# A change to a kernel

A Trainium2 kernel in raw Bass. Each change is traced through the code before it is run; then its result is given, and at the end why.

## The inputs

From the reference program:

~~~python
D_MODEL = 1024
BATCH = 1
SEQ = 512
DEPTH = 2
DEC_BATCH = 8
DEC_SEQ = 4
PAST_LEN = 1024
PAGE_SIZE = 128
R_HEADS = 4
R_DK = 128
R_DV = 256
R_CHUNK = 128
R_QK = R_HEADS * R_DK
R_V = R_HEADS * R_DV
M_HEADS = 8
M_DH = 64
M_W = M_HEADS * M_DH
M_BLOCK = 256
M_TOPK = 3
M_QBLOCK = 128
ROPE_THETA = 10000.0
D_FF = -(-8 * D_MODEL // (3 * 256)) * 256
IN_WIDTH = 2 * R_QK + 2 * R_V + 3 * M_W + 2 * D_MODEL
NORM_EPS = 1e-6
kernel_name = "hybrid_retention_moba_decoder_step"
_drawn_inputs = setup_inputs
def setup_inputs(seed: int = 0) -> dict:
    key = jax.random.key(seed)
    ks = jax.random.split(key, 18)
    f32 = jnp.float32
    n_pages = PAST_LEN // PAGE_SIZE
    n_pool = (DEC_BATCH * n_pages * 5) // 4
    def nrm(k, shape, scale):
        return jax.random.normal(k, shape, f32) * scale
    perm = jax.random.permutation(ks[5], n_pool)[: DEC_BATCH * n_pages]
    return {
        "x_prompt": nrm(ks[0], (BATCH, SEQ, D_MODEL), 1.0),
        "x_sample": nrm(ks[1], (DEC_BATCH, DEC_SEQ, D_MODEL), 1.0),
        "cache_k": nrm(ks[2], (DEPTH, n_pool, PAGE_SIZE, M_HEADS, M_DH), 1.0),
        "cache_v": nrm(ks[3], (DEPTH, n_pool, PAGE_SIZE, M_HEADS, M_DH), 1.0),
        "state_ret": nrm(ks[4], (DEPTH, DEC_BATCH, R_HEADS, R_DK, R_DV), 1.0),
        "page_table": perm.reshape(DEC_BATCH, n_pages).astype(jnp.int32),
        "g_mix": 1.0 + nrm(ks[6], (DEPTH, D_MODEL), 0.02),
        "w_in": nrm(ks[7], (DEPTH, D_MODEL, IN_WIDTH), D_MODEL ** -0.5),
        "w_br_ret": nrm(ks[8], (DEPTH, R_V, D_MODEL), R_V ** -0.5),
        "w_br_att": nrm(ks[9], (DEPTH, M_W, D_MODEL), M_W ** -0.5),
        "w_out": nrm(ks[10], (DEPTH, D_MODEL, D_MODEL), D_MODEL ** -0.5),
        "g_ffn": 1.0 + nrm(ks[11], (DEPTH, D_MODEL), 0.02),
        "w_gu": nrm(ks[12], (DEPTH, D_MODEL, 2 * D_FF), D_MODEL ** -0.5),
        "w_down": nrm(ks[13], (DEPTH, D_FF, D_MODEL), D_FF ** -0.5),
        "g_final": 1.0 + nrm(ks[14], (D_MODEL,), 0.02),
    }
def setup_inputs(seed=0):
    import zlib
    import numpy as np
    out = dict(_drawn_inputs(seed))
    spreads = {}
    factors = {'g_ffn': 2.758, 'g_final': 2.861}
    for name, (base, spread) in spreads.items():
        noise = np.random.default_rng([zlib.crc32(name.encode()), seed]).standard_normal(out[name].shape)
        drawn = base * np.exp(spread * noise) if base else spread * noise
        out[name] = __import__('jax').numpy.asarray(drawn.astype(out[name].dtype))
    for name, factor in factors.items():
        out[name] = (out[name] * factor).astype(out[name].dtype)
    return out
~~~

## The kernel

This version passes the check below. Parts that the changes do not touch are left out, as marked.

~~~python
from contextlib import ExitStack, contextmanager
import numpy as np
import concourse.bass as bass
from concourse import mybir
F32 = mybir.dt.float32
F32R = mybir.dt.float32r
I32 = mybir.dt.int32
ALU = mybir.AluOpType
ACT = mybir.ActivationFunctionType
AX = mybir.AxisListType.X
P = 128
D_MODEL, SEQ, DEPTH = 1024, 512, 2
# ... lines 13 to 17 left out
NS = DEC_B * DEC_L
N = SEQ + NS
HALF = N // 2
KT = D_MODEL // P
FT = D_FF // P
TT = SEQ // P + 1
ROWS = [P] * (TT - 1) + [NS]
# ... lines 25 to 29 left out
UC = 256
# ... lines 31 to 41 left out
U0, T0, _u, _t = {}, {}, 0, 1
for _n, _a, _b in PHASES:
    U0[_n], T0[_n] = _u, _t
    _u, _t = _u + _a, _t + _b
NU, NT = _u, _t - 1
NX = 4 * KT + FT
# ... lines 48 to 63 left out
def shape_constants():
# ... lines 65 to 90 left out
    ds = q[None, :] - q[:, None]
# ... lines 92 to 129 left out
def build(nc, x_prompt, x_sample, cache_k, cache_v, state_ret, page_table, g_mix, w_in, w_br_ret, w_br_att,
# ... lines 131 to 142 left out
    XT = at("XT", [P, KT, N])
    G1 = at("G1", [P, KT, N], F32, 16512)
    XN = XT[:, :, SEQ:N]
# ... lines 146 to 148 left out
    XH, XL = at("XH", [P, KT, N], F32R), at("XL", [P, KT, N], F32R)
    RAW = at("RAW", [P, 2, 8 * UC])
    WHOFF = top[0]
    WH, WL = at("WH", [P, 2, 8 * UC], F32R), at("WL", [P, 2, 8 * UC], F32R)
    FIX = at("FIX", [P, 2 * P])
    IDENT, ONES = FIX[:, 0:P], FIX[:, P:2 * P]
    STK = at("STK", [P, NS])[:]
    GT = at("GT", [P, 40])
# ... lines 157 to 162 left out
    SM = at("SM", [P, 96])
    RT, RTK, VAR = SM[:, 0:5], SM[:, 5:10], SM[:, 10:15]
    NM, RSUM, RINV = SM[:, 20:24], SM[:, 36:40], SM[:, 92:96]
    SSQ, RMS, RRS = SM[:, 24:28], SM[:, 28:32], SM[:, 32:36]
    BS, BM, PEN, BIAS, EQ = SM[:, 40:44], SM[:, 44:49], SM[:, 50:54], SM[:, 54:59], SM[:, 60:64]
    SUM0 = SM[:, 40:45]
# ... lines 169 to 197 left out
    GREG = R1 + 32 * N
# ... lines 199 to 227 left out
    XIN = at("XIN", [P, TT, D_MODEL], F32, GREG)
    GIN = at("GIN", [40, P], F32, GREG + TT * 4096)
    XSQ = at("XSQ", [P, TT, D_MODEL], F32, GREG + TT * 4096 + 512)
    YO = at("YO", [P, TT, D_MODEL], F32, GREG)
    GD = at("GD", [P, KT, P], F32, EAOFF)
    PS = ctx.enter_context(nc.psum_tensor("PS", [P, 8, 512], F32))
# ... lines 234 to 240 left out
    x_in = [sem("x_in0"), sem("x_in1"), sem("x_in2")]
    xs_in = sem("xs_in")
    cl_in = sem("cl_in")
    landed = [sem("landed0"), sem("landed1")]
    hi_ready, lo_ready, half_done = sem("hi_ready"), sem("lo_ready"), sem("half_done")
    tile_done, tile_free = sem("tile_done"), sem("tile_free")
    rot_free = sem("rot_free")
    dve_own = sem("dve_own")
    xt_done, xt_copied, g_ready, x_lo = sem("xt_done"), sem("xt_copied"), sem("g_ready"), sem("x_lo")
    sq_ready, sq_added, nsum, nvar, nrt, ndiag, nbc = (sem(s) for s in ("sq_ready", "sq_added", "nsum", "nvar", "nrt", "ndiag", "nbc"))
# ... lines 251 to 263 left out
    stk_ready, xs_kept, xn_ready, own_done, own_act, rs_done, rvs_ready = (
        sem(s) for s in ("stk_ready", "xs_kept", "xn_ready", "own_done", "own_act", "rs_done", "rvs_ready"))
# ... lines 266 to 274 left out
    sig_done, val_ready, hi_val = sem("sig_done"), sem("val_ready"), sem("hi_val")
# ... lines 276 to 283 left out
    def raw_chunks(j):
        return RAW[:, j, :].rearrange("p (q c) -> p q c", q=4)
# ... lines 286 to 300 left out
    def diag(t, row):
        a = t[:, 0, 0:4]
        return bass.AP(a.tensor, a.offset + 0, [list(a.ap[0]), [256, 4], [36, 8], [1, 4]])
# ... lines 304 to 307 left out
            used = [r % 2 == q % 2 for q in range(r)]
            return r % 2, PG[:, r % 2], sum(used), V_STEP // 2 + len(range(r % 2, V_STEP, 3))
        slot, before = (r - V_STEP) % 3, (r - V_STEP) // 3
        keys = V_STEP // 2 if slot < 2 else 0
        buf = PG[:, slot] if slot < 2 else PGE[:]
        return slot, buf, keys + before, keys + len(range(slot, V_STEP, 3))
    def row_bank(name, f):
        if name == "rqk" and f < 2:
            return 1, slice(f * UC, (f + 1) * UC)
# ... lines 317 to 323 stand in the diff
            u, i = divmod(r, TT - 1)
            out += [u * TT, u * TT + 1] if i == 0 else [u * TT + 1 + i]
        return out
    def filler(q):
        return q + 3 if q < N_PAGES else q + 5
    def out_bank(h):
        return PS[:, 5 + h // 2, (h % 2) * 256:(h % 2 + 1) * 256]
    def pages(eng, lay, seqs, arrived, between=None):
        for r in range(4 * N_PAGES):
# ... lines 333 to 335 left out
            for b in seqs:
# ... lines 337 to 345 left out
                src = (cache_k, cache_v)[r // (2 * N_PAGES)][bass.ds(lay, 1), bass.ds(page, 1)]
                eng.dma_start(buf[:, b, :], src.rearrange("o n p h d -> p (o n h d)")).then_inc(arrived[slot], 16)
    @block.sync
    def _(sp):
        sp.dma_start(FIX[:], consts_fixed).then_inc(consts_in, 16)
        for i, c in enumerate(X_PIECES):
            sp.dma_start(XIN[:, 0:TT - 1, c], x_prompt[0].rearrange("(t p) d -> p t d", p=P)[:, :, c]).then_inc(x_in[i], 16)
        sp.dma_start(PTAB[:], page_table.rearrange("b n -> (b n)").unsqueeze(0)).then_inc(ptab_in, 16)
        with sp.Fori(0, DEPTH) as lay:
            def unit(u, slot, parts):
                (hold if isinstance(u, int) else wait)(sp, lo_ready, lay * NU + u + 1)
                if isinstance(u, int) and 2 <= u < U0["br_att"] + 2:
                    hold(sp, tile_done, lay * NT + T0["mqk"] + (u - 2) * TT + {2: ORDERS["mqk"].index(TT - 1), U0["rqk"] + 2: ORDERS["rqk"].index(TT - 1)}.get(u, 0) + 1)
# ... lines 359 to 376 left out
            sp.dma_start(XTD.ap()[:, :, SEQ:N], XN).then_inc(xs_kept, 16)
            for j in range(2):
                full(U0["mqk"] + 2 + j, j, w_in, KT, C_MQ + (2 + j) * UC)
                if j == 0:
                    sp.dma_start(XTD.ap()[:, :, 0:SEQ], XT[:, :, 0:SEQ]).then_inc(xt_kept, 16)
# ... lines 382 to 426 left out
        sp.wait_ge(lo_ready, DEPTH * NU + 1)
# ... lines 428 to 439 left out
    def _(pool):
        pool.memset(MHALF, -0.5).then_inc(mhalf_set, 1)
        pool.wait_ge(mhalf_set, 1)
        pool.memset(SM[:, 89:90], 0.0).then_inc(tile_done, 1)
        pool.memset(SM[:, 87:88], 0.0).then_inc(tile_free, 3)
        pool.memset(SM[:, 88:89], 0.0).then_inc(rot_free, 2)
# ... lines 446 to 450 left out
        with pool.Fori(0, DEPTH) as lay:
# ... lines 452 to 459 left out
            pool.dma_start(k_sample[bass.ds(lay, 1)].rearrange("o b l h d -> (o b l) (h d)"), KSO).then_inc(kv_out, 16)
# ... lines 461 to 486 left out
            for k in range(KT):
                hold(pool, x_lo, lay * NX + X0["br_ret"] + k + 1)
                if k >= 4:
                    hold(pool, xt_back[k - 4], lay * 32 + 16)
                pool.dma_start(XT[:, k, :], XTD.ap()[:, k, :]).then_inc(xt_back[k % 4], 16)
            hold(pool, x_lo, lay * NX + X0["out"] + KT)
            hold(pool, xg_done, lay + 1)
            pool.dma_start(XTF.ap(), XT[:]).then_inc(xf_kept, 16)
            norm(2 * lay + 2)
            hold(pool, tile_done, lay * NT + T0["down"])
            hold(pool, xf_kept, lay * 16 + 16)
            pool.dma_start(XT[:], XTF.ap()).then_inc(xf_back, 16)
# ... lines 499 to 505 left out
    def _(pe):
        def square_sums(count, bank=4):
            pe.wait_ge(sq_added, 8 * count)
            for t in range(TT - 1):
                pe.matmul(PS[:, bank, t:t + 1], EB[:, 1, t * P:(t + 1) * P], ONES[:, 0:1], start=True, stop=True)
            for j in range(KG):
                last = pe.matmul(PS[NS * j:NS * j + NS, bank, TT - 1:TT], EB[:, 1, SEQ:N], ONES[:, 0:1],
                                 start=True, stop=True)
            last.then_inc(nsum, 1)
        def spread(count, banks):
            pe.wait_ge(ndiag, count)
            for t in range(TT - 1):
                pe.matmul(PS[:, banks[0], t * P:(t + 1) * P], ONES, DIAG[:, t, :], start=True, stop=True)
# ... lines 519 to 527 stand in the diff
            if m in (0, 2, 4):
                pe.wait_ge(x_in[m // 2], 16)
            if m == 2:
                pe.wait_ge(g_ready, 1)
            if m >= 4:
                pe.wait_ge(xt_copied, m - 3)
            for t, n in enumerate(ROWS):
                bank = (4 + 2 * m + (t == TT - 1)) % 8
                dst = PS[:, bank, t * P:(t + 1) * P] if t < TT - 1 else PS[:, bank, 0:NS]
                last = pe.transpose(dst, XIN[0:n, t, m * P:(m + 1) * P], IDENT[0:n, 0:n])
            last.then_inc(xt_done, 1)
        x, kk = (XH, XL), list(range(KT))
        with pe.Fori(0, DEPTH) as lay:
            def split_ready(u):
                pe.wait_ge(lo_ready, lay * NU + u + 1 + 2)
            def sample_part(u, bank, parts):
                raw = RAW[:, u % 2, :].rearrange("p (k c) -> p k c", c=UC)
                pe.wait_ge(xn_ready, lay + 1)
                for i in parts:
                    for j in range(KG):
# ... lines 548 to 553 stand in the diff
                wh = WH[:, u % 2, :].rearrange("p (k c) -> p k c", c=UC)
                wl = WL[:, u % 2, :].rearrange("p (k c) -> p k c", c=UC)
# ... lines 556 to 568 stand in the diff
                    last = pe.matmul(out, b, wh[:, k], start=False, stop=k == KT - 1)
                last.then_inc(tile_done, 1)
            def token_part(name, f, ks):
                u, t = row_tile(name, f)
                n = ROWS[t]
                wh = WH[:, u % 2, :].rearrange("p (k c) -> p k c", c=UC)
                wl = WL[:, u % 2, :].rearrange("p (k c) -> p k c", c=UC)
                bank, cols = row_bank(name, f)
                out = PS[0:n, bank, cols]
                if ks[0] == 0:
                    split_ready(U0[name] + u)
                    pe.wait_ge(tile_free, lay * NT + T0[name] + f + 1)
                if t == TT - 1:
                    last = sample_part(u, bank, (0, 1) if len(ks) == KT else (ks[0] // 4,))
                for k in ks if t < TT - 1 else ():
                    a, b = XH[:, k, t * P:t * P + n], XL[:, k, t * P:t * P + n]
                    pe.matmul(out, a, wh[:, k], start=k == 0, stop=False)
                    pe.matmul(out, a, wl[:, k], start=False, stop=False)
                    last = pe.matmul(out, b, wh[:, k], start=False, stop=k == KT - 1)
                if ks[-1] == KT - 1:
                    last.then_inc(tile_done, 1)
            def feature_tile(tile, pair, slot, cols, c0, kts, rhs, first=True, final=True, part=None,
                             depth=4):
                wh = WH[:, slot, 0:len(kts) * cols].rearrange("p (k c) -> p k c", c=cols)
                wl = WL[:, slot, 0:len(kts) * cols].rearrange("p (k c) -> p k c", c=cols)
                hi, lo = rhs
                if first:
                    pe.wait_ge(tile_free, lay * NT + tile + 3 - depth)
                for i, k in enumerate(kts):
                    if part is not None and k not in part:
                        continue
                    for a, w, x in ((0, wh, hi), (1, wh, lo), (2, wl, hi)):
# ... lines 601 to 606 left out
                if final:
                    last.then_inc(tile_done, 1)
                return last
            def unit2_late(u, slot, tile, rhs, x_at):
                split_ready(u)
                kk = range(KT)
                pe.wait_ge(x_lo, x_at - 2)
                feature_tile(tile, 2 * slot, slot, UC, 0, kk, rhs, final=False, part=kk[:6])
                feature_tile(tile + 1, 2 * slot + 1, slot, UC, P, kk, rhs, final=False, part=kk[:6])
                pe.wait_ge(x_lo, x_at)
                feature_tile(tile, 2 * slot, slot, UC, 0, kk, rhs, first=False, part=kk[6:])
                feature_tile(tile + 1, 2 * slot + 1, slot, UC, P, kk, rhs, first=False, part=kk[6:])
            def unit2(u, slot, tile, kts, rhs):
                split_ready(u)
                feature_tile(tile, 2 * slot, slot, UC, 0, kts, rhs)
                feature_tile(tile + 1, 2 * slot + 1, slot, UC, P, kts, rhs)
            def transposes(srcs, base, pairs, between):
                for j, src in enumerate(srcs):
                    if j >= 2:
                        done = tr_act if j % 2 == 0 else tr_dve
                        pe.wait_ge(done, lay * 8 + base // 2 + j // 2)
                    for t, n in enumerate(ROWS):
                        bank = pairs[j % 2][t == TT - 1]
                        if t < TT - 1:
                            pe.transpose(PS[:, bank, t * P:(t + 1) * P], src(t), IDENT)
                        else:
                            pe.matmul(PS[:, bank, 0:NS], src(t), STK, start=True, stop=True).then_inc(tr_done, 1)
                    between(j)
                if base:
# ... lines 636 to 645 stand in the diff
            def key_rows(h):
                return lambda t: RK[:, t, h * P:(h + 1) * P] if t < TT - 1 else RKP[:, h * P:(h + 1) * P]
            def sample_kv(j):
                if j == 3:
                    pe.wait_ge(tile_free, lay * NT + T0["rqk"] + 2)
                    pe.matmul(PS[0:NS, 0, :], STK, QK[:, TT - 1, 512:1024], start=True, stop=True).then_inc(own_done, 1)
                if j == 7:
                    pe.matmul(PS[0:NS, 1, :], STK, MVP, start=True, stop=True).then_inc(own_done, 1)
# ... lines 654 to 683 left out
            def attend(s):
# ... lines 685 to 690 left out
                elif t == 0:
                    pe.wait_ge(tile_free, lay * NT + T0["rqk"] + 4)
# ... lines 693 to 704 left out
            for s in range(16):
# ... lines 706 to 711 left out
                if s == 1:
                    pe.wait_ge(tile_free, lay * NT + T0["rqk"] + 3)
# ... lines 714 to 769 left out
            def turn_sample_probs(g):
# ... lines 771 to 776 left out
                pe.transpose(PS[0:NS, 2, 0:P], SP_[g][:, PAST:PAST + NS], IDENT).then_inc(pts_done, 1)
# ... lines 778 to 813 left out
            pe.wait_ge(tile_free, lay * NT + T0["br_att"] + 2)
# ... lines 815 to 908 left out
            pe.wait_ge(tile_free, lay * NT + T0["br_ret"] + 2)
            pe.wait_ge(ot_act, lay * 5 + 5)
            pe.wait_ge(ot_dve, lay * 5 + 5)
            pe.wait_ge(x_lo, lay * NX + X0["rg"] + KT)
# ... lines 913 to 935 left out
            def seven(f, j):
# ... lines 937 to 944 left out
                def product(q, w, bank, n, start=False):
                    if isinstance(f, int) and f == NC:
                        pe.wait_ge(q_lo, lay * 7 + n)
                    wh, wl = (v.rearrange("p (k c) -> p k c", c=P) for v in w)
# ... lines 949 to 957 left out
                pe.wait_ge(tile_free, lay * NT + 2 * f + T0["gu"])
# ... lines 959 to 964 left out
                pe.wait_ge(lo_ready, lay * NU + f + (U0["gu"] + 3))
# ... lines 966 to 969 left out
                product(Q22, t_chunk(t34, 1), a_bank, 7).then_inc(tile_done, 2)
# ... lines 971 to 977 left out
            def down_pair(i, depth):
                for m in range(2):
                    for j in range(2):
                        u, tile = U0["down"] + 4 * i + 2 * m + j, T0["down"] + 2 * i + m
                        split_ready(u)
                        pe.wait_ge(x_lo, lay * NX + (X0["gu"] + (FT // 2 if j == 0 else FT)))
# ... lines 984 to 990 left out
        pe.wait_ge(tile_free, DEPTH * NT + 3)
        pe.wait_ge(gd_ready, DEPTH)
        for t, n in enumerate(ROWS):
# ... lines 994 to 996 left out
            for m in range(KT):
                last = pe.matmul(PS[0:n, (0, 2, 6)[t % 3] + m // 4, (m % 4) * P:(m % 4 + 1) * P],
                                 XT[:, m, t * P:t * P + n], GD[:, m, :], start=True, stop=True)
            last.then_inc(tr_done, 1)
            if t == 1:
                square_sums(2 * DEPTH + 1)
    @block.scalar
    def _(act):
        def x_parts(m, gcol, ready, squared):
            hold(act, *ready)
            act.activation(XH[:, m, :], XT[:, m, :], ACT.Copy, scale=GT[:, gcol]).then_inc(hi_val, 1)
            hold(act, sq_added, squared)
            act.activation(EB[:, 0, :], XT[:, m, :], ACT.Square).then_inc(sq_ready, 1)
        act.dma_start(GIN[0:16, :], g_mix.rearrange("l (m p) -> (l m) p", p=P)).then_inc(g_in, 16)
        act.dma_start(GIN[16:32, :], g_ffn.rearrange("l (m p) -> (l m) p", p=P)).then_inc(g_in, 16)
        act.dma_start(GIN[32:40, :], g_final.rearrange("(m p) -> m p", p=P)).then_inc(g_in, 16)
        act.dma_start(XIN[0:NS, TT - 1, :], x_sample.rearrange("b l d -> (b l) d")).then_inc(xs_in, 16)
        act.wait_ge(dve_own, 1)
        act.activation(XSQ[NS:2 * NS, TT - 1, 0:1], SUM0[NS:2 * NS, 0:1], ACT.Copy)
        act.wait_ge(g_ready, 1)
        for m in range(KT):
# ... lines 1018 to 1033 stand in the diff
                            else lay * (NU * 16) + u * 16 + (32 - 16 * slot))
                act.wait_ge(*prev)
                act.activation(WH[:, slot, 0:n], RAW[:, slot, 0:n], ACT.Copy).then_inc(hi_ready, 1)
            def ahead(name, i, j, per, n=8 * UC):
                split(2 * i + (U0[name] + j + 1), (j + 1) % 2, n,
                      (tile_done, lay * NT + T0[name] + per * j + i * (2 * per)))
            def done(tile):
                act.wait_ge(tile_done, lay * NT + tile + 1)
            def value_tile(name, f, dst, bank):
                u, t = row_tile(name, f)
                act.wait_ge(tile_done, lay * NT + T0[name] + f + 1)
                act.activation(dst[:, u * UC:(u + 1) * UC], PS[:, bank, 0:UC],
                               ACT.Copy, scale=RT[:, t:t + 1]).then_inc(tile_free, 1)
            def to_rotate(f):
                u, t = row_tile("rqk", f)
                act.wait_ge(tile_done, lay * NT + T0["rqk"] + f + 1)
                act.wait_ge(rot_free, lay * 40 + 20 + f + 1)
                bank, cols = row_bank("rqk", f)
                act.activation(XS[:, f % 2, :], PS[:, bank, cols], ACT.Copy,
                               scale=(RT if u < 2 else RTK)[:, t:t + 1]).then_inc(tile_free, 1)
            for u in range(4):
                ahead("mqk", u // 2, u % 2, TT)
                if u == 0:
                    act.wait_ge(rt_ready, lay + 1)
                for f in range(u * TT, (u + 1) * TT):
                    t = row_tile("mqk", f)[1]
                    done(T0["mqk"] + f)
                    act.wait_ge(rot_free, lay * 40 + f + 1)
                    act.activation(XS[:, f % 2, :], PS[:, first_bank(f), 0:UC], ACT.Copy,
                                   scale=RT[:, t:t + 1]).then_inc(tile_free, 1)
# ... lines 1064 to 1090 left out
            for j, dst in enumerate((KSO, MVS[0:NS, :])):
                act.wait_ge(own_done, lay * 2 + j + 1)
                act.activation(dst, PS[0:NS, j, :], ACT.Copy).then_inc(own_act, 1)
            act.wait_ge(kp_out, lay * 16 + 16)
            def attended(hp):
                act.wait_ge(pv_done, lay * 4 + hp + 1)
                act.activation(MOH[:, hp, 0:SEQ], PS[:, hp % 2, :], ACT.Copy).then_inc(mo_hi, 1)
            exp(0)
            for s in range(16):
# ... lines 1100 to 1105 left out
                act.activation(PT[:, s % 2, :, 0:(t + 1) * P], PS[:, 6:8, 0:(t + 1) * P], ACT.Copy).then_inc(pt_evac, 1)
# ... lines 1107 to 1111 left out
            def exp_group(g):
# ... lines 1113 to 1119 left out
                act.activation(SP_[g][:, PAST:PAST + NS], PS[:, 7, g * NS:(g + 1) * NS], ACT.Exp,
                               bias=BIAS[:, 4:5], scale=M_SCALE, accum_out=ES[:, 4:5]).then_inc(e_done, 1)
            def keys_turned(q, seqs):
                for b in seqs:
# ... lines 1124 to 1126 left out
                    act.activation(KTT[q % 2][:, b, :, :], PS[:, (4 * q + b + 2) % 3, :].rearrange("p (k c) -> p k c", c=P),
                                   ACT.Copy).then_inc(kt_act, 1)
# ... lines 1129 to 1135 left out
            def attended_sample(g):
                act.wait_ge(mos_done, lay * 2 + g + 1)
                act.activation(MOH[:, :, SEQ + 16 * g:SEQ + 16 * (g + 1)],
                               PS[:, 5, g * 64:g * 64 + 64].rearrange("p (k c) -> p k c", c=16),
                               ACT.Copy).then_inc(mos_hi, 1)
# ... lines 1141 to 1160 left out
            def sample_value(f):
                h = f // TT
                act.wait_ge(tile_done, lay * NT + T0["rv"] + f + 1)
                act.activation(RVP[:, h // 2, h % 2 * UC:(h % 2 + 1) * UC], PS[:, row_bank("rv", f)[0], 0:UC],
                               ACT.Copy, scale=RT[:, TT - 1:TT]).then_inc(tile_free, 1)
# ... lines 1166 to 1185 left out
            for j in range(0, 8, 2):
                act.wait_ge(tr_done, lay * 16 + 8 + j + 1)
                act.activation(RTT[:, j, 0:SEQ], PS[:, 6, :], ACT.Copy)
                act.activation(RTT[:, j, SEQ:N], PS[:, 7, 0:NS], ACT.Copy).then_inc(tr_act, 1)
                if j == 4:
                    act.wait_ge(rs_done, lay + 1)
                    act.activation(RVS[:], PS[:, 1, 0:UC], ACT.Copy).then_inc(rvs_ready, 1)
            attended_sample(1)
            def square_out(c):
                act.wait_ge(o_done, lay * 4 + c + 1)
                for h in range(R_HEADS):
                    last = act.activation(ROT[:, 2 * h:2 * h + 2, c * P:(c + 1) * P],
                                          out_bank(h).rearrange("p (a c) -> p a c", a=2), ACT.Square,
                                          accum_out=SSQ[:, h:h + 1])
# ... lines 1200 to 1206 left out
            def out_turned(c):
                act.wait_ge(ot_done, lay * 5 + c + 1)
                act.activation(ROT[:, 0:4, c * P:(c + 1) * P], PS[:, 5, :].rearrange("p (k c) -> p k c", c=P),
                               ACT.Copy).then_inc(ot_act, 1)
            def sig(tile, dst, src, e):
                act.wait_ge(tile_free, lay * NT + tile + 3)
# ... lines 1213 to 1222 left out
            def gate_tile(k):
                sig(k + T0["rg"], k % 2, k % 2, k)
                act.wait_ge(val_ready, lay * NVAL + k + (V0N["rg"] + 1))
                act.activation(ROH[:, k, 0:SEQ], ROT[:, k, 0:SEQ], ACT.Copy).then_inc(hi_val, 1)
# ... lines 1227 to 1232 left out
            act.activation(QM[:, 1, :], PS[:, 5, 0:256], ACT.Square, accum_out=SSQ[:, 0:1]).then_inc(ssq_ready, 1)
            act.wait_ge(rms_ready, lay * 5 + 5)
            act.activation(QM[:, 0, :], PS[:, 5, 0:256], ACT.Copy, scale=RRS[:, 0:1]).then_inc(o_scaled, 1)
            ahead("br_ret", 0, 0, 2)
            act.wait_ge(ot_done, lay * 5 + 5)
            act.activation(ROT[:, 0:8:2, SEQ:N], PS[:, 4, 0:P].rearrange("p (h c) -> p h c", c=NS),
                           ACT.Copy).then_inc(ot_act, 1)
            act.wait_ge(rot_gated, lay + 1)
            act.activation(ROH[:, :, SEQ:N], ROT[:, :, SEQ:N], ACT.Copy).then_inc(hi_rot, 1)
            act.wait_ge(st_out, lay * 16 + 16)
            def branch_ret(i):
                for j in range(2):
                    if not (isinstance(i, int) and j == 0):
                        ahead("br_ret", i, j, 2)
                    for m in range(2):
                        if j == 0:
                            sig(4 * i + (T0["br_ret"] + m), m, m, 0)
                        else:
                            hold(act, val_ready, lay * NVAL + 2 * i + (V0N["br_ret"] + m + 1))
                            k = bass.ds(2 * i + m, 1)
                            act.activation(MH[:, k, :], G1[:, k, :], ACT.Copy).then_inc(hi_val, 1)
# ... lines 1254 to 1263 left out
            def gu(i, j):
                sig(4 * i + (2 * j + T0["gu"]), 0, 0, 0)
                hold(act, val_ready, lay * NVAL + 2 * i + (V0N["gu"] + j + 1))
                act.activation(AH[:, bass.ds(2 * i + j, 1), :], EA[:, 1:2, :], ACT.Copy).then_inc(hi_val, 1)
            def unit_done(f):
                act.wait_ge(tile_done, lay * NT + 2 * f + (T0["gu"] + 2))
            def quad_hi(n, q, src):
# ... lines 1271 to 1274 left out
                act.activation(q[0][:], src, ACT.Copy).then_inc(q_hi, 1)
            def a_high(f, j):
# ... lines 1277 to 1287 left out
                act.activation(a_part(f, j, 0), raw_chunks(j)[:, 1:4], ACT.Copy).then_inc(ha_ready, 1)
            def t12_high(f, j):
# ... lines 1290 to 1293 left out
                act.activation(t12(f, 0), raw_t12(j), ACT.Copy).then_inc(h12_ready, 1)
            def t34_high(f, j):
# ... lines 1296 to 1298 left out
                act.activation(t34(f, 0), raw_t34(j), ACT.Copy).then_inc(hi_ready, 1)
            def copy(f, dst, src, n):
                act.wait_ge(prod, lay * (6 * NSU) + 6 * (f - NC) + n)
                act.activation(dst, PS[:, src, 0:HALF], ACT.Copy).then_inc(copied, 1)
# ... lines 1303 to 1306 left out
            def hidden_high(f):
                hold(act, val_ready, lay * NVAL + f + (V0N["gu"] + 1))
                dst = HIDDEN_HI[f].unsqueeze(1) if isinstance(f, int) else AH[:, bass.ds(f, 1), :]
                act.activation(dst, EA[:, 1:2, :], ACT.Copy).then_inc(hi_val, 1)
# ... lines 1311 to 1381 left out
        for t, n in enumerate(ROWS):
            act.wait_ge(tr_done, DEPTH * 16 + t + 1)
            act.activation(YO[0:n, t, 0:512], PS[0:n, (0, 2, 6)[t % 3], :], ACT.Copy,
                           scale=RT[0:n, t:t + 1]).then_inc(y_act, 1)
    @block.vector
    def _(dve):
        own = Order(dve, dve_own)
# ... lines 1389 to 1392 left out
        def variance(count, bank=4):
            dve.wait_ge(nsum, count)
            dve.tensor_scalar(VAR, PS[:, bank, 0:TT], 1.0 / D_MODEL, EPS, ALU.mult, ALU.add).then_inc(nvar, 1)
        def spread_rt(count):
            dve.wait_ge(nrt, count)
            dve.tensor_tensor(DIAG, IDENT.unsqueeze(1).to_broadcast([P, TT, P]),
                              RT.unsqueeze(2).to_broadcast([P, TT, P]), ALU.mult).then_inc(ndiag, 1)
        def take_rt(count, banks):
            dve.wait_ge(nbc, count)
            dve.tensor_copy(RSTDB[:, 0:SEQ], PS[:, banks[0], :])
            dve.tensor_copy(RSTDB[:, SEQ:N], PS[:, banks[1], 0:NS]).then_inc(rt_taken, 1)
        def low_x(m, gcol, hi, squared):
            dve.wait_ge(hi_val, hi)
            dve.scalar_tensor_tensor(out=XL[:, m, :], in0=XT[:, m, :], scalar=GT[:, gcol],
                                     in1=XH[:, m, :].bitcast(F32), op0=ALU.mult, op1=ALU.subtract).then_inc(x_lo, 1)
            dve.wait_ge(sq_ready, squared + (TT + 1 - KT))
            dve.wait_ge(sq_added, squared)
            dve.tensor_tensor(EB[:, 1, :], EB[:, 1, :], EB[:, 0, :], ALU.add).then_inc(sq_added, 1)
        dve.memset(SM[:, 90:91], 0.0).then_inc(lo_ready, 2)
        own.mark(dve.memset(SUM0, 0.0))
        dve.wait_ge(consts_in, 16)
        dve.tensor_reduce(STK, IDENT.rearrange("p (j c) -> p c j", c=NS), AX, ALU.add).then_inc(stk_ready, 1)
        dve.wait_ge(xt_done, 1)
        dve.tensor_copy(GT[:], PS[:, 0, 0:40]).then_inc(g_ready, 1)
        dve.wait_ge(g_ready, 1)
# ... lines 1418 to 1435 stand in the diff
        last.then_inc(sq_added, KT)
        with dve.Fori(0, DEPTH) as lay:
            own.base, own.n, start = lay * LAYER_MARKS + own.n, 0, own.n
            def split(u, slot, n):
                dve.wait_ge(hi_ready, lay * NU + u + 1)
                dve.tensor_tensor(WL[:, slot, 0:n], RAW[:, slot, 0:n], WH[:, slot, 0:n].bitcast(F32),
                                  ALU.subtract).then_inc(lo_ready, 1)
            def half_split(u, slot, part):
                dve.wait_ge(hi_ready, lay * NU + u + 1)
                c = slice(part * 4 * UC, (part + 1) * 4 * UC)
                ins = dve.tensor_tensor(WL[:, slot, c], RAW[:, slot, c], WH[:, slot, c].bitcast(F32), ALU.subtract)
                if part == 1:
                    ins.then_inc(lo_ready, 1)
            def ahead(name, i, j, n=8 * UC):
                split(2 * i + (U0[name] + j + 1), (j + 1) % 2, n)
            def rotate(src, dst, cos, sin, n, heads, pairs, before):
                s = pairs(src)
                w = s[0].shape[-1]
                c = cos.unsqueeze(1).to_broadcast([n, heads, w])
                z = sin.unsqueeze(1).to_broadcast([n, heads, w])
# ... lines 1456 to 1461 left out
                own.mark(dve.tensor_tensor(b2, s[0], z, ALU.mult))
                own.wait()
                d = pairs(dst)
                dve.tensor_tensor(d[0], a1, a2, ALU.subtract)
                dve.tensor_tensor(d[1], b1, b2, ALU.add).then_inc(rot_free, 1)
            def rope_pairs(a):
                v = a.rearrange("p (h z w) -> p h z w", z=2, w=32)
                return v[:, :, 0, :], v[:, :, 1, :]
# ... lines 1470 to 1481 stand in the diff
                    dve.wait_ge(cl_in, lay * 16 + 16)
                for f in range(u * TT, (u + 1) * TT):
                    t = row_tile("mqk", f)[1]
                    dve.wait_ge(tile_free, lay * NT + T0["mqk"] + f + 3)
                    rotate(XS[:, f % 2, :], QK[:, t, u * UC:(u + 1) * UC], cl("cosm")[:, t * 32:(t + 1) * 32],
                           cl("sinm")[:, t * 32:(t + 1) * 32], P, 4, rope_pairs, lay * 40 + f + 2)
            for j in range(2):
                ahead("mv", 0, j)
# ... lines 1490 to 1503 left out
            def row_max(s):
# ... lines 1505 to 1507 left out
                own.mark(dve.tensor_tensor(d, d, cl("causal").unsqueeze(1).to_broadcast([P, 2, P]), ALU.add))
# ... lines 1509 to 1511 left out
            def attended(hp):
                dve.wait_ge(mo_hi, lay * 4 + hp + 1)
                dve.tensor_tensor(MOL[:, hp, 0:SEQ], PS[:, hp % 2, :], MOH[:, hp, 0:SEQ].bitcast(F32),
                                  ALU.subtract).then_inc(mo_lo, 1)
# ... lines 1516 to 1572 left out
            def attended_sample(g):
                dve.wait_ge(mos_hi, lay * 2 + g + 1)
                cols = slice(SEQ + 16 * g, SEQ + 16 * (g + 1))
                dve.tensor_tensor(MOL[:, :, cols], PS[:, 5, g * 64:g * 64 + 64].rearrange("p (k c) -> p k c", c=16),
                                  MOH[:, :, cols].bitcast(F32), ALU.subtract).then_inc(mos_lo, 1)
            def rotated(f):
                u, t = row_tile("rqk", f)
                dve.wait_ge(tile_free, lay * NT + T0["rqk"] + f + 3)
# ... lines 1581 to 1622 left out
            for j in range(1, 8, 2):
                dve.wait_ge(tr_done, lay * 16 + 8 + j + 1)
                dve.tensor_copy(RTT[:, j, 0:SEQ], PS[:, 2, :])
                dve.tensor_copy(RTT[:, j, SEQ:N], PS[:, 3, 0:NS]).then_inc(tr_dve, 1)
# ... lines 1627 to 1630 left out
            for t in range(TT - 1):
                k = RK[:, t, :].rearrange("p (h c) -> p h c", c=P)
                dve.tensor_tensor(k, k, cl("kdec").unsqueeze(2).to_broadcast([P, 4, P]), ALU.mult).then_inc(kd_ready, 1)
# ... lines 1634 to 1649 left out
            def done(tile):
                dve.wait_ge(tile_done, lay * NT + tile + 1)
            def scaled(tile, p, dst):
                done(tile)
                dve.tensor_tensor(halves(dst), pair[p], RB, ALU.mult).then_inc(tile_free, 1)
            def branch_att(c, m):
# ... lines 1656 to 1658 left out
                dve.tensor_tensor(halves(G1[:, 2 * c + m, :]), pair[0], halves(EB[:, m, :]), ALU.mult).then_inc(tile_free, 1)
# ... lines 1660 to 1694 left out
            dve.tensor_tensor(KM[:], RKS[:].unsqueeze(1).to_broadcast([P, DEC_B, P]),
                              cl("seqm").unsqueeze(2).to_broadcast([P, DEC_B, P]), ALU.mult).then_inc(km_ready, 1)
            def gate_scaled(k):
                done(k + T0["rg"])
                dve.tensor_tensor(halves(EA[:, k % 2, :]), pair[0], RB, ALU.mult).then_inc(tile_free, 1)
            def gated(k):
# ... lines 1701 to 1705 left out
                dve.tensor_tensor(ROT[:, k, 0:SEQ], EA[:, m, 0:SEQ], ROT[:, k, 0:SEQ], ALU.mult).then_inc(val_ready, 1)
            def low_gated(k):
                dve.wait_ge(hi_val, lay * NX + X0["rg"] + k + 1)
# ... lines 1709 to 1729 left out
            dve.tensor_copy(ROT[:, 1:8:2, SEQ:N], PS[:, 5, 0:P].rearrange("p (h c) -> p h c", c=NS)).then_inc(ot_dve, 1)
# ... lines 1731 to 1733 left out
            dve.tensor_tensor(ROT[:, :, SEQ:N], ROT[:, :, SEQ:N], SGATE[:], ALU.mult).then_inc(rot_gated, 1)
            dve.wait_ge(st_out, lay * 16 + 16)
            dve.wait_ge(hi_rot, lay + 1)
            dve.tensor_tensor(ROL[:, :, SEQ:N], ROT[:, :, SEQ:N], ROH[:, :, SEQ:N].bitcast(F32), ALU.subtract)\
                .then_inc(x_lo, KT)
            for b in range(4):
                dve.wait_ge(sn_out[b], lay * 32 + 32)
            dve.wait_ge(x_lo, lay * NX + X0["rg"] + KT)
            def branch_ret(i):
                for j in range(2):
                    if not (isinstance(i, int) and i == j == 0):
                        ahead("br_ret", i, j)
                    for m in range(2):
# ... lines 1747 to 1749 left out
                        else:
                            dve.wait_ge(sig_done, lay * NSIG + 2 * i + (S0N["br_ret"] + m + 1))
                            done(tile)
                            dve.tensor_tensor(halves(EA[:, m, :]), pair[2 + m], halves(EB[:, m, :]), ALU.mult)\
                                .then_inc(tile_free, 1)
# ... lines 1755 to 1758 left out
                            dve.tensor_tensor(ML[:, k, :], G1[:, k, :], MH[:, k, :].bitcast(F32),
                                              ALU.subtract).then_inc(x_lo, 1)
# ... lines 1761 to 1763 left out
            def residual(tile, p, k, gcol, hi, squared, back=None):
# ... lines 1765 to 1769 left out
                dve.tensor_tensor(v, v, pair[p], ALU.add).then_inc(tile_free, 1)
                dve.wait_ge(tile_free, lay * NT + tile + 3)
# ... lines 1772 to 1948 left out
~~~

## The check

Each version is built for the chip and then run in the instruction-level simulator with its race detector on. The run must end, and the outputs must be finite and agree with the reference within bounds. A version can fail by a data race, a semaphore race, a deadlock, NaN or inf, wrong values, a read of memory that it has not written, or a refusal by the build. The simulator fills memory that was never written with NaN and refuses most reads of bytes that still belong to an earlier tile.

## Change 1, to the kernel above

~~~diff
--- before.py
+++ after.py
@@ -317,7 +317,7 @@
         return (3, 6)[f % 2], slice(0, UC)
     X_PIECES = (slice(0, 256), slice(256, 512), slice(512, D_MODEL))
     def first_bank(f):
-        return (0, 2, 1, 3)[f % 4]
+        return {4: 5, 5: 7}.get(f, (0, 2, 1, 3)[f % 4])
     def value_tiles(g, p):
         step, out = g * N_PAGES + p, []
         for r in ((0, 1) if step == 0 else (step + 1,) if step + 1 < 4 * (TT - 1) else ()):
@@ -519,9 +519,13 @@
             pe.matmul(PS[:, banks[1], 0:NS], ONES[0:NS, :], DIAG[0:NS, TT - 1, 0:NS], start=True, stop=True)\
                 .then_inc(nbc, 1)
         pe.wait_ge(consts_in, 16)
+        for i in range(16):
+            pe.transpose(PS[:, 1, 0:P], IDENT, IDENT)
         pe.wait_ge(stk_ready, 1)
         pe.wait_ge(g_in, 48)
         pe.transpose(PS[:, 0, 0:40], GIN[:], IDENT[0:40, 0:40]).then_inc(xt_done, 1)
+        for i in range(18):
+            pe.transpose(PS[:, 1, 0:P], IDENT, IDENT)
         for m in range(KT):
             if m == 0:
                 pe.wait_ge(xs_in, 16)
@@ -548,6 +552,32 @@
                         last = pe.matmul(PS[NS * j:NS * j + NS, bank, 0:UC], XN[:, 2 * j + i, :], raw[:, 2 * j + i],
                                          start=i == 0, stop=i == 1)
                 return last
+            def first_tiles():
+                wh = WH[:, 0, :].rearrange("p (k c) -> p k c", c=UC)
+                wl = WL[:, 0, :].rearrange("p (k c) -> p k c", c=UC)
+                def rows_at(x, k, t):
+                    return x[:, k, t * P:(t + 1) * P]
+                def out(t):
+                    return PS[:, first_bank(t), 0:UC]
+                pe.wait_ge(hi_ready, lay * NU + 1)
+                pe.wait_ge(tile_free, lay * NT + T0["mqk"] + 2)
+                for k in kk:
+                    if k in (0, 6, 7):
+                        pe.wait_ge(hi_val, lay * NX + max(6, k + 1))
+                    for t in range(3):
+                        pe.matmul(out(t), rows_at(XH, k, t), wh[:, k], start=k == 0, stop=False)
+                for t in range(3):
+                    for k in kk:
+                        if t == 0:
+                            pe.wait_ge(x_lo, lay * NX + k + 1)
+                        pe.matmul(out(t), rows_at(XL, k, t), wh[:, k], start=False, stop=False)
+                split_ready(U0["mqk"])
+                for t in range(3):
+                    if t == 2:
+                        square_sums(2 * lay + 1)
+                    for k in kk:
+                        last = pe.matmul(out(t), rows_at(XH, k, t), wl[:, k], start=False, stop=k == KT - 1)
+                    last.then_inc(tile_done, 1)
             def first_tile(f):
                 u, t = row_tile("mqk", f)
                 n = ROWS[t]
@@ -556,13 +586,11 @@
                 out = PS[0:n, first_bank(f), 0:UC]
                 if f % TT == 0:
                     split_ready(U0["mqk"] + u)
-                pe.wait_ge(tile_free, lay * NT + T0["mqk"] + (max(2, f - 1) if f else 1))
+                pe.wait_ge(tile_free, lay * NT + T0["mqk"] + (f - 1 if f > 5 else 2))
                 if t == TT - 1:
                     sample_part(u, first_bank(f), (0, 1)).then_inc(tile_done, 1)
                     return
                 for k in kk:
-                    if f == 0 and k in (0, 6, 7):
-                        pe.wait_ge(x_lo, lay * NX + KT - {0: 2, 6: 1, 7: 0}[k])
                     a, b = XH[:, k, t * P:t * P + n], XL[:, k, t * P:t * P + n]
                     pe.matmul(out, a, wh[:, k], start=k == 0, stop=False)
                     pe.matmul(out, a, wl[:, k], start=False, stop=False)
@@ -636,10 +664,9 @@
                     to_columns(1)
                 pe.wait_ge(tr_act, lay * 8 + base // 2 + 4)
                 pe.wait_ge(tr_dve, lay * 8 + base // 2 + 4)
-            for f in range(6 * TT):
+            first_tiles()
+            for f in range(3, 6 * TT):
                 first_tile(f)
-                if f == 0:
-                    square_sums(2 * lay + 1)
             pe.wait_ge(rot_free, lay * 40 + 22)
             def rows_of(a, j):
                 return lambda t: a[:, t, j * P:(j + 1) * P]
@@ -1018,16 +1045,14 @@
             act.wait_ge(xt_copied, m + 1)
             hi_x = act.activation(XH[:, m, :], XT[:, m, :], ACT.Copy, scale=GT[:, m:m + 1])
             hi_x.then_inc(hi_val, 1)
-            if m >= 3:
-                n = ROWS[m - 3]
-                for h in range(3):
-                    act.wait_ge(x_in[h], 16)
-                act.wait_ge(xs_in, 16)
-                act.activation(XSQ[0:n, m - 3, :], XIN[0:n, m - 3, :], ACT.Square, accum_out=SUM0[0:n, m - 3:m - 2])\
-                    .then_inc(sq_ready, 1)
-            if m == 4:
+            if m == 5:
                 act.wait_ge(landed[0], 32)
                 act.activation(WH[:, 0, :], RAW[:, 0, :], ACT.Copy).then_inc(hi_ready, 1)
+        for h in range(3):
+            act.wait_ge(x_in[h], 16)
+        act.wait_ge(xs_in, 16)
+        for t, n in enumerate(ROWS):
+            act.activation(XSQ[0:n, t, :], XIN[0:n, t, :], ACT.Square, accum_out=SUM0[0:n, t:t + 1]).then_inc(sq_ready, 1)
         with act.Fori(0, DEPTH) as lay:
             def split(u, slot, n, prev):
                 act.wait_ge(landed[slot], (lay * NU // 2 + u // 2 + 1) * 32 if isinstance(u, int)
@@ -1418,18 +1443,16 @@
         own.wait()
         def input_tile(m):
             dve.wait_ge(xt_done, m + 2)
-            dve.tensor_copy(XT[:, m, 0:SEQ], PS[:, (4 + 2 * m) % 8, :])
-            dve.tensor_copy(XT[:, m, SEQ:N], PS[:, (5 + 2 * m) % 8, 0:NS]).then_inc(xt_copied, 1)
-        input_tile(0)
+            b = (4 + 2 * m) % 8
+            dve.tensor_copy(XT[:, m, :], PS[:, b:b + 2, :].rearrange("p a c -> p (a c)")[:, 0:N]).then_inc(xt_copied, 1)
         for m in range(KT):
-            if m + 1 < KT:
-                input_tile(m + 1)
+            input_tile(m)
+        for m in range(KT):
             dve.wait_ge(hi_val, m + 1)
             dve.scalar_tensor_tensor(out=XL[:, m, :], in0=XT[:, m, :], scalar=GT[:, m:m + 1],
                                      in1=XH[:, m, :].bitcast(F32), op0=ALU.mult, op1=ALU.subtract).then_inc(x_lo, 1)
-            if m == 5:
-                dve.wait_ge(hi_ready, 1)
-                dve.tensor_tensor(WL[:, 0, :], RAW[:, 0, :], WH[:, 0, :].bitcast(F32), ALU.subtract).then_inc(lo_ready, 1)
+        dve.wait_ge(hi_ready, 1)
+        dve.tensor_tensor(WL[:, 0, :], RAW[:, 0, :], WH[:, 0, :].bitcast(F32), ALU.subtract).then_inc(lo_ready, 1)
         dve.wait_ge(sq_ready, TT)
         for t, n in enumerate(ROWS):
             last = dve.tensor_scalar(EB[:, 1, t * P:t * P + n], IDENT[:, 0:n], SUM0[:, t:t + 1], None, ALU.mult)
@@ -1470,12 +1493,12 @@
             def retnet_pairs(a):
                 v = a.rearrange("p (h w z) -> p h w z", z=2, w=64)
                 return v[:, :, :, 0], v[:, :, :, 1]
+            dve.wait_ge(xs_kept, lay * 16 + 16)
+            dve.tensor_tensor(XN, XN, GT[:, bass.ds(lay * KT, KT)].unsqueeze(2).to_broadcast([P, KT, NS]),
+                              ALU.mult).then_inc(xn_ready, 1)
             variance(2 * lay + 1)
             dve.wait_ge(nrt, 2 * lay + 1)
             dve.tensor_scalar(RTK, RT, R_DK ** -0.5, None, ALU.mult).then_inc(rt_ready, 1)
-            dve.wait_ge(xs_kept, lay * 16 + 16)
-            dve.tensor_tensor(XN, XN, GT[:, bass.ds(lay * KT, KT)].unsqueeze(2).to_broadcast([P, KT, NS]),
-                              ALU.mult).then_inc(xn_ready, 1)
             for u in range(4):
                 ahead("mqk", u // 2, u % 2)
                 if u == 0:
~~~

### Trace

1. The diff in order.
- `first_bank`: f=4 goes to bank 5 and f=5 to bank 7; the rest keep (0,2,1,3)[f%4].
- PE prologue: 16 and then 18 extra transposes of IDENT into bank 1, columns 0:128.
- `first_tiles()` is new: tiles 0, 1, 2 in banks 0, 2, 1. It waits on hi_ready, tile_free, hi_val and x_lo, then `split_ready`; `square_sums` sits before t==2.
- `first_tile`: the tile_free bound changes, and the x_lo waits of f==0 go.
- Loop: `first_tiles()`, then f from 3 to 29.
- ACT prologue: the WH copy moves from m==4 to m==5, and the XSQ squares follow the m loop.
- DVE prologue: one two-bank copy per input tile, all eight first, then the XL products, then the WL split.
- DVE layer: the xs_kept wait and the XN scaling move ahead of `variance`.

2. Warm-up transposes. IDENT is part of FIX, and `pe.wait_ge(consts_in, 16)` stands before them. Bank 1 is next written by input tile m=2, at (4+4)%8 = 0 plus its sample bank 1, on the same PE. MATMULs complete in program order by the Trainium skill's TensorE page. The DVE copy of GT reads bank 0 only. No collision arises here.

3. Is the two-bank copy legal and in bounds? b = 4,6,0,2,4,6,0,2 for m = 0..7. The flattened view 0:544 covers all of bank b and 32 columns of b+1. The PE writes exactly those: four 128-column blocks, then `PS[:, bank, 0:NS]` over all 128 partitions. b+2 never exceeds 8. The advanced details page says trn2 can read several PSUM banks in one instruction. The slice fits `XT[:, m, :]`.

4. PE against DVE inside the prologue. For m>=4 the PE waits xt_copied >= m-3: m=4 waits 1 (tile 0, banks 4,5), m=7 waits 4 (tile 3, banks 2,3). Each reuse is covered. The final occupants are m=4 in 4,5; m=5 in 6,7; m=6 in 0,1; m=7 in 2,3.

5. Can the new DVE order deadlock? Tiles 0..7 need xt_done up to 9. The PE needs only xt_copied up to 4, which comes from copies already made. ACT needs xt_copied m+1 and landed[0]. DVE then takes hi_val 1..8 and hi_ready 1. No cycle shows in those lines.

6. tile_free bounds. Pool adds 3 at the start. With T0["mqk"] = 1, if mqk is the first phase, f=3,4,5 wait lay*NT+3, so nothing of this layer. Bank 3, bank 5 and bank 7 are then first uses in the layer. f=6 waits T0+5 = 6, so tiles 0,1,2 are freed, and bank 1 held tile 2. f=7 waits 7, tiles 0..3 freed, bank 3 held tile 3. f=8 takes bank 0, with tile 0 long freed. f=29 follows the same rule. The rotation holds.

7. What orders the first writes of `first_tiles` in layer 0 against the last input-tile reads? After the m=7 transposes the PE meets only these waits:
`pe.wait_ge(hi_ready, lay * NU + 1)` is 1;
`pe.wait_ge(tile_free, lay * NT + T0["mqk"] + 2)` is 3, which Pool's memset gives;
`pe.wait_ge(hi_val, lay * NX + max(6, k + 1))` is 6 at k=0.
Then k=0 writes bank 0 (t=0), bank 2 (t=1) and bank 1 (t=2), columns 0:256.

8. What hi_val 6 proves: ACT's XH[5] came after `act.wait_ge(xt_copied, m + 1)` = 6, so tiles 0..5 are copied. Tile 6 needs xt_copied 7 and tile 7 needs 8. DVE's copy of m=6 reads banks 0,1, and its copy of m=7 reads banks 2,3. Neither is implied.

9. Does hi_ready 1 supply it? ACT issues the WH copy at m==5, before its wait for xt_copied 7. It adds only landed[0] >= 32. The SP lines around the weight load are partly left out. The earlier code bounds them for tile 7: DVE waited hi_ready 1 at m==5, when only `input_tile(6)` had been issued, and `input_tile(7)` came behind that wait. Had landed[0] needed tile 7's copy, that version would have deadlocked. So landed[0] cannot order bank 2's reader.

10. Is there another path from `input_tile(7)` to the t=1, k=0 write? The waits of hi_val 7 at k=6 and 8 at k=7 come after it, and so do the x_lo waits. xt_copied 8 is asked by ACT only before XH[7]. The PE's own xt_copied waits end at 4. The path is absent: DVE may read bank 2 while the PE writes it, and a start=True write would replace tile 7's columns before the copy takes them.

11. How the earlier code closed this: `pe.wait_ge(x_lo, lay * NX + KT - {0: 2, ...}[k])` gave x_lo 6 at k=0, and DVE issued `input_tile(6)` before XL[5]. Only bank 0 was touched, and bank 2 came with f=1, after x_lo 8. Both the wait and the restriction to one bank have gone. The likely timing is kind, since ACT's 2048-column WH copy takes about 2 µs, but time is no order. The Trainium skill's PSUM page asks for semaphore guarding by bank × quadrant, and all four quadrants are shared here.

12. The remaining places. The three open accumulation groups lie in three banks, so start flags do not clear one another. `square_sums` writes bank 4 after x_lo 8, so tile 4's copy is done; nsum needs sq_added 8, which DVE gives without awaiting PE's tiles.

13. The XN scaling in layer 0 follows DVE's hi_val 8, so ACT's reads of XT are finished, and xs_kept covers the DMA read. SP's units 2 and 3, whose tile_done holds need PE tiles, stand after the xs_kept DMA. The SP lines before it are left out, so its other waits cannot be read. Squares after the m loop still give sq_ready TT.

14. Ranking. The certain fault is the missing order between DVE's read of input tile 7 in bank 2 (and, by the printed lines, tile 6 in banks 0,1) and the first matmuls of `first_tiles` in layer 0. It lies at the very start, ahead of anything later in the layer. The forecast is a data race on PSUM, reported even where the simulated times happen not to overlap.

Verdict before the run: it fails with a data race (chance of passing: 13 in 100).

### Result

The version failed with a data race.

~~~text
RaceCondition: Single-core race (core 0)
WRITE(SM_62) without proper synchronization with prior op READ(SM_62) which is Activation instruction #5, but this WRITE is only synchronized with Activation instructions through #0.
Prior Instruction I-11392 : ACT Activation wait:S[dve_own]>=1 out=[dt.float32@XSQ_129_set+167936:[[5120, 32], [1, 1]]] in=[dt.float32@SM_62_set+3112:[[96, 32], [1, 1]], 0, 1, 0] func=ActivationFunctionType.Copy 
Current Instruction I-11416 : ACT Activation wait:S[xs_in]>=16 out=[dt.float32@XSQ_129_set:[[5120, 128], [1, 1024]], dt.float32@SM_62_set+40:[[96, 128], [1, 1]]] in=[dt.float32@XIN_127_set:[[5120, 128], [1, 1024]], 0, 1, 0] func=ActivationFunctionType.Square  update:S[sq_ready]++1
~~~

## Trying a fix

The prior READ is ACT's copy from `SUM0[NS:2 * NS, 0:1]`; the current WRITE is the t=0 square, whose `accum_out` covers `SUM0[0:n, 0:1]`, the same column on all 128 partitions. Both run on ACT and need a semaphore between them. Earlier, `input_tile(3)` followed DVE's wait for hi_val 2, so ACT's wait for xt_copied 4 came back round with its own progress. Running all eight `input_tile` calls first cuts that loop. Waiting for ACT's own hi_val KT before the squares restores it. The moved XN write has likely the same slip: XL[7] reads XT, and nothing printed ties xs_kept to that read, so DVE should wait for x_lo. Steps 7 to 10 found another gap: PE needs xt_copied KT before `first_tiles`.

~~~diff
--- before.py
+++ after.py
@@ -541,4 +541,5 @@
                 last = pe.transpose(dst, XIN[0:n, t, m * P:(m + 1) * P], IDENT[0:n, 0:n])
             last.then_inc(xt_done, 1)
+        pe.wait_ge(xt_copied, KT)
         x, kk = (XH, XL), list(range(KT))
         with pe.Fori(0, DEPTH) as lay:
@@ -1049,4 +1050,5 @@
                 act.wait_ge(landed[0], 32)
                 act.activation(WH[:, 0, :], RAW[:, 0, :], ACT.Copy).then_inc(hi_ready, 1)
+        act.wait_ge(hi_val, KT)
         for h in range(3):
             act.wait_ge(x_in[h], 16)
@@ -1495,4 +1497,5 @@
                 return v[:, :, :, 0], v[:, :, :, 1]
             dve.wait_ge(xs_kept, lay * 16 + 16)
+            dve.wait_ge(x_lo, lay * NX + KT)
             dve.tensor_tensor(XN, XN, GT[:, bass.ds(lay * KT, KT)].unsqueeze(2).to_broadcast([P, KT, NS]),
                               ALU.mult).then_inc(xn_ready, 1)
~~~

hi_val 8 comes from ACT instructions after the reported read, so the square's write is ordered. The PE wait covers every input-tile read, and those DVE copies need only transposes already issued. DVE's x_lo count is already issued at the layer's start, so none of the three waits closes a cycle. The remaining risk is a left-out DMA or load into the XIN or XSQ region that relied on the squares preceding hi_val 8, or on another lost ordering. Chance of passing: 72 in 100.

The patched version passed the check.

The run confirms the three waits together; none was tested alone, nor was the version run on a chip. ACT's wait cures the reported pair but asks for more than needed: hi_val 1 already follows the read. PE's wait holds the first tiles until tiles 6 and 7 are copied, as the reuse of banks 0 to 2 needs; no run reported that gap. The x_lo wait rests on a guess at left-out SP lines.

## Why change 1 failed

The rule comes from the message: between two activations on ACT, as here, a write after a read of the same bytes needs a completion path. Before the change, DVE's wait for hi_val 2 ahead of `input_tile(3)` carried it back to ACT. On a chip this pair is likely harmless: ScalarE's queue is strict FIFO, eight XH copies and the WH copy lie between, and no printed line uses the copied value. That is an inference, since neither version was run on a chip.

The trace in hindsight. The forecast was right. The cause was wrong: steps 7 to 10 decided it on PSUM banks 0 to 2, while the message names SM column 40 on ACT. Step 13 touched the moved squares only for the sq_ready count and missed the lost hi_val path. Step 14 is false in placing the reported race on PSUM: the pair is on SM, in the ACT prologue, before the layer loop. The bank gap itself recounts correctly (hi_val 6 proves tiles 0 to 5; tile 6 sat in 0,1, tile 7 in 2,3), but no run reported it.

To carry over. When one engine's waits are regrouped ahead of or behind its increments, list which completions each increment used to prove to the other engine, and recheck that engine's own earlier reads and writes, dummy instructions included, against its later accesses to the same bytes, `accum_out` writes included. Two reads by ACT need no order.
